# A change to a kernel

A Trainium2 kernel in Tile. Each change is traced through the code before it is run; then its result is given, and at the end why.

## The inputs

From the reference program:

~~~python
D_MODEL = 1024
BATCH = 1
SEQ = 1024
DEPTH = 2
HEAD_DIM = 64
ROT_DIM = HEAD_DIM // 4
ROPE_THETA = 500000.0
A_HEADS = (D_MODEL // 2) // (2 * HEAD_DIM)
B_HEADS = (D_MODEL // 2) // HEAD_DIM
KV_LORA = D_MODEL // 4
IDX_HEADS = 4
IDX_DIM = 64
TOPK_MAX = 256
QBLOCK = 128
C_WIDTH = D_MODEL // 2
CONV_W = 3
POOL_WINDOWS = (2, 4, 8, 16)
POOL_WIDTH = D_MODEL // 2
POOL_GROUP = POOL_WIDTH // len(POOL_WINDOWS)
MEM_LEN = 256
X_HEADS = 4
X_HEAD_DIM = D_MODEL // 8
D_FF = 4 * D_MODEL
EPS = 1e-6
N_EVEN = (DEPTH + 1) // 2
N_ODD = DEPTH // 2
EVEN_SPLITS = (A_HEADS * 2 * HEAD_DIM, A_HEADS * 2 * HEAD_DIM, A_HEADS * 2 * HEAD_DIM,
               B_HEADS * HEAD_DIM, KV_LORA, IDX_HEADS * IDX_DIM, IDX_DIM, IDX_HEADS)
EVEN_IN = sum(EVEN_SPLITS)
ODD_SPLITS = (C_WIDTH, C_WIDTH, C_WIDTH, POOL_WIDTH)
ODD_IN = sum(ODD_SPLITS)
kernel_name = 'hybrid_diff_dsa_conv_pool_trunk'
~~~

The reference program's inputs, by name, type and shape:

~~~text
x: float32 [1, 1024, 1024]
mem: float32 [1, 256, 1024]
positions: int32 [1, 1024]
g_mix: float32 [2, 1024]
g_xattn: float32 [2, 1024]
g_mem: float32 [2, 1024]
g_mlp: float32 [2, 1024]
wq_x: float32 [2, 1024, 512]
wkv_x: float32 [2, 1024, 1024]
gq_x: float32 [2, 128]
gk_x: float32 [2, 128]
wo_x: float32 [2, 512, 1024]
w_up: float32 [2, 1024, 4096]
w_down: float32 [2, 4096, 1024]
w_in_e: float32 [1, 1024, 2628]
gq_a: float32 [1, 64]
gk_a: float32 [1, 64]
lam_q1: float32 [1, 64]
lam_k1: float32 [1, 64]
lam_q2: float32 [1, 64]
lam_k2: float32 [1, 64]
g_sub_a: float32 [1, 128]
g_kv_b: float32 [1, 256]
w_kv_up_b: float32 [1, 256, 1024]
gq_b: float32 [1, 64]
gk_b: float32 [1, 64]
g_kidx: float32 [1, 64]
w_out_e: float32 [1, 1024, 1024]
w_in_o: float32 [1, 1024, 2048]
conv_w: float32 [1, 3, 512]
w_pool: float32 [1, 4, 128, 128]
pool_scale: float32 [1, 512]
w_out_o: float32 [1, 1024, 1024]
~~~

## The kernel

This version passes the check below. Parts that the changes do not touch are left out, as marked.

~~~python
from contextlib import ExitStack
import numpy as np
import concourse.bass as bass
import concourse.tile as tile
from concourse import mybir
from concourse.masks import make_identity
F32 = mybir.dt.float32
F32R = mybir.dt.float32r
BF = mybir.dt.bfloat16
I32 = mybir.dt.int32
AF = mybir.ActivationFunctionType
ALU = mybir.AluOpType
AX = mybir.AxisListType
PSUM = bass.MemoryType.PSUM
DRAM = bass.MemoryType.DRAM
P = 128
D = 1024
S = 1024
NC = D // P
NT = S // P
HW_ = 512
EPS = 1e-6
TOPK = 256
NEG = -1e30
BIG = 3.0e38
LAM_INIT = 0.8 - 0.6 * float(np.exp(-0.3 * 0))
INV = [float(v) for v in (np.float32(500000.0) ** (-np.arange(0, 16, 2, dtype=np.float32) / np.float32(16.0))).astype(np.float32)]
EXT = [max(256, (t + 1) * P) for t in range(NT)]
EOFF = [sum(EXT[:t]) for t in range(NT + 1)]
SOFF = [sum(EXT[2:t]) for t in range(2, NT + 1)]
def drain(gen):
    for _ in gen:
        pass
def weave(side, filler, each=None):
    owed = 0.0
    for want in side:
        owed += want if each is None else each
        while owed > 0:
            v = next(filler, None)
            if v is None:
                break
            owed -= v
def body(tc, x, mem, positions, g_mix, g_xattn, g_mem, g_mlp, wq_x, wkv_x, gq_x, gk_x,
         wo_x, w_up, w_down, w_in_e, gq_a, gk_a, lam_q1, lam_k1, lam_q2, lam_k2,
         g_sub_a, g_kv_b, w_kv_up_b, gq_b, gk_b, g_kidx, w_out_e, w_in_o, conv_w,
         w_pool, pool_scale, w_out_o, out, dbg=None):
    nc = tc.nc
    act = nc.scalar.activation
    V = nc.vector
    G = nc.gpsimd
    dbg = dbg or {}
    def tap(name, ap):
        if name in dbg:
            nc.gpsimd.dma_start(dbg[name], ap)
    top = ExitStack()
    def pool(name, space=None, st=top, bufs=1, **kw):
        if space is not None:
            kw["space"] = space
        return st.enter_context(tc.tile_pool(name=name, bufs=bufs, **kw))
    cp = pool("const")
    dr = pool("dram", DRAM)
    auxp = pool("aux")
    def aux(name, dt=F32):
        return auxp.tile([P, 1040], dt, name=name, tag="aux", bufs=8)
    nc.scalar.preload_act_table_set("natural_log_exp_and_others")
    ident = cp.tile([P, P], F32, name="ident")
    make_identity(nc, ident)
    ones_d = cp.tile([P, P], F32, name="ones_d")
    G.memset(ones_d, 1.0 / D)
    ones_h = cp.tile([P, P], F32, name="ones_h")
    G.memset(ones_h, 1.0 / P)
    epst = cp.tile([P, 1], F32, name="epst")
    G.memset(epst, EPS)
    grow = cp.tile([P, P], F32, name="grow")
    G.memset(grow, 0.0)
    gat = {}
    row = 0
    for nm, ap in (("g_mix", g_mix), ("g_xattn", g_xattn), ("g_mem", g_mem), ("g_mlp", g_mlp),
                   ("conv_w", conv_w.rearrange("o i c -> (o i) c")), ("pool_scale", pool_scale),
                   ("gq_x", gq_x), ("gk_x", gk_x), ("g_kv_b", g_kv_b), ("g_sub_a", g_sub_a)):
# ... lines 81 to 85 left out
    gcol = cp.tile([P, P], F32, name="gcol")
    def gc(nm, i):
        j = gat[nm] + i
        return gcol[:, j:j + 1]
    def split(src, H, L, scale=None, E=None):
        if scale is None:
            act(H, src, AF.Copy)
            (E or V).tensor_sub(L, src, H.bitcast(F32))
        else:
            act(H, src, AF.Copy, scale=scale)
            V.scalar_tensor_tensor(L, src, scale, H.bitcast(F32), op0=ALU.mult, op1=ALU.subtract)
    def zero(o, like):
        V.tensor_scalar(o, like, BIG, 0.0, op0=ALU.is_gt, op1=ALU.mult)
    def mm3(ps, a, b, first, last):
        (aH, aL), (bH, bL) = a, b
        nc.tensor.matmul(ps, aH, bH, start=first, stop=False)
        nc.tensor.matmul(ps, aH, bL, start=False, stop=False)
        nc.tensor.matmul(ps, aL, bH, start=False, stop=last)
    def newton(o, v, y, t, eps):
        V.scalar_tensor_tensor(t, v, eps, y, op0=ALU.add, op1=ALU.mult)
        V.scalar_tensor_tensor(t, t, -0.5, y, op0=ALU.mult, op1=ALU.mult)
        V.scalar_tensor_tensor(o, t, 1.5, y, op0=ALU.add, op1=ALU.mult)
    def rsqrt(o, ms, y, t, scale=1.0):
        if scale != 1.0:
            V.tensor_scalar(ms, ms, scale, None, op0=ALU.mult)
        act(y, ms, AF.Ln, bias=epst)
        act(y, y, AF.Exp, scale=-0.5)
        newton(o, ms, y, t, EPS)
    xTd = dr.tile([NC, P, S], F32, name="xTd")
    qkvd = dr.tile([S, 8, 3, P], F32, name="qkvd")
    mkvd = dr.tile([2, 2, P, 1024], F32, name="mkvd")
    def mk_w(st, n):
        wp = pool("wp", st=st)
        def wunit(src, a, b, name, E=None):
            raw = wp.tile([P, 1024], F32, name=name + "r", tag="wr", bufs=2)
            nc.sync.dma_start(raw[:, :a * b].rearrange("p (a b) -> p a b", a=a), src)
            H = wp.tile([P, 1024], F32R, name=name + "h", tag="wh", bufs=n)
            L = wp.tile([P, 1024], F32R, name=name + "l", tag="wl", bufs=n)
            split(raw[:, :a * b], H[:, :a * b], L[:, :a * b], E=E)
            return (H[:, :a * b].rearrange("p (a b) -> p a b", a=a),
                    L[:, :a * b].rearrange("p (a b) -> p a b", a=a))
        return wunit
    def kcols(w, c0, n):
        return w.rearrange("(c p) n -> p c n", p=P)[:, :, c0:c0 + n]
    att = ExitStack()
    ap_ = pool("att", st=att)
    bias = ap_.tile([P, EOFF[NT]], BF, name="bias")
    fq = ap_.tile([P, NT, 16], F32, name="fq")
    nfq = ap_.tile([P, NT, 16], F32, name="nfq")
    fk = ap_.tile([P, NT, 16], F32, name="fk")
    lam = ap_.tile([P, 1], F32, name="lam")
    tri = ap_.tile([P, 256], BF, name="tri")
    identb = ap_.tile([P, P], BF, name="identb")
    V.tensor_copy(identb, ident)
    G.memset(tri, 0.0)
    G.affine_select(tri[:, :P], tri[:, :P], pattern=[[-1, P]], compare_op=ALU.is_ge, fill=NEG, base=0,
# ... lines 142 to 149 left out
    psp = pool("ps1", PSUM, st=p1)
    wunit = mk_w(p1, 4)
    def mm(name):
        return psp.tile([P, 512], F32, name=name, tag="mm", bufs=8)
    def op(name):
        return opp.tile([P, HW_], F32R, name=name, tag="op", bufs=32)
    def tmp(name, dt=F32):
        return lp.tile([P, 512], dt, name=name, tag="tmp", bufs=4)
    def sm(name, shape):
        return lp.tile(shape, F32, name=name, tag=name)
    xs = []
    for t in range(NT):
        xt = aux(f"x{t}")
        nc.sync.dma_start(xt[:, :D], x[0, t * P:(t + 1) * P, :])
        xs.append(xt)
        if t == 3:
            widx = [wunit(kcols(w_in_e[0], 2304, 324)[:, k0:k1, :], k1 - k0, 324, "wi", V)
                    for k0, k1 in ((0, 3), (3, 6), (6, 8))]
    pg = mm("pg")
    nc.tensor.transpose(pg[:, :P], grow, ident)
    V.tensor_copy(gcol, pg[:, :P])
# ... lines 171 to 176 left out
    def prep_x(hf):
        for c in range(NC):
            ps = mm("xtp")
            for i in range(4):
                nc.tensor.transpose(ps[:, i * P:(i + 1) * P], xs[4 * hf + i][:, c * P:(c + 1) * P], ident)
            H, L = op("xgH"), op("xgL")
            split(ps, H, L, gc("g_mix", c))
            xg[hf][c] = (H, L)
            xc = tmp("xc")
            if c % 2:
                V.tensor_copy(xc, ps)
            else:
                act(xc, ps, AF.Copy)
            nc.sync.dma_start(xTd[c, :, hf * HW_:(hf + 1) * HW_], xc)
            yield 0.5
    def stat_x(hf):
        for t in range(4 * hf, 4 * hf + 4):
            jk = lp.tile([P, 1024], BF, name="junk", tag="junk", bufs=1)
            act(jk, xs[t][:, :D], AF.Square, accum_out=ssq[:, t:t + 1])
        sl = slice(4 * hf, 4 * hf + 4)
        rsqrt(r[:, sl], ssq[:, sl], ry[:, sl], rt[:, sl], 1.0 / D)
        V.tensor_scalar(r16[:, sl], r[:, sl], 1.0 / 16.0, None, op0=ALU.mult)
    drain(prep_x(0))
    stat_x(0)
    cosT = lp.tile([P, NT, 8], F32, name="cosT")
    sinT = lp.tile([P, NT, 8], F32, name="sinT")
    posi = lp.tile([P, NT], I32, name="posi")
# ... lines 204 to 206 left out
    ang = lp.tile([P, NT, 8], F32, name="ang", tag="qky", bufs=4)
    for i in range(8):
        V.tensor_scalar(ang[:, :, i], posf, INV[i], None, op0=ALU.mult)
    nn = lp.tile([P, NT, 8], F32, name="nn", tag="qky", bufs=4)
    rr = lp.tile([P, NT, 8], F32, name="rr", tag="qky", bufs=4)
# ... lines 212 to 215 left out
    MAGIC = 12582912.0
    V.tensor_scalar(nn, ang, float(1 / (2 * np.pi)), None, op0=ALU.mult)
    V.tensor_scalar(nn, nn, MAGIC, None, op0=ALU.add)
    V.tensor_scalar(nn, nn, MAGIC, None, op0=ALU.subtract)
    for cc, src in ((c1, ang), (c2, rr), (c3, rr), (c4, rr)):
        V.scalar_tensor_tensor(rr, nn, -cc, src, op0=ALU.mult, op1=ALU.add)
    V.tensor_scalar(rr, rr, 0.5, None, op0=ALU.mult)
    r2 = lp.tile([P, NT, 8], F32, name="r2", tag="qky", bufs=4)
    V.tensor_mul(r2, rr, rr)
    def horner(o, cs):
        V.tensor_scalar(o, r2, cs[-1], cs[-2], op0=ALU.mult, op1=ALU.add)
        for cc in cs[-3::-1]:
            V.tensor_mul(o, o, r2)
            V.tensor_scalar(o, o, cc, None, op0=ALU.add)
    fac = [1.0]
    for i in range(1, 16):
        fac.append(fac[-1] * i)
    horner(nn, [(-1.0) ** i / fac[2 * i + 1] for i in range(7)])
    V.tensor_mul(nn, nn, rr)
    horner(rr, [(-1.0) ** i / fac[2 * i] for i in range(8)])
    V.scalar_tensor_tensor(sinT, nn, 2.0, rr, op0=ALU.mult, op1=ALU.mult)
    V.scalar_tensor_tensor(cosT, nn, -2.0, nn, op0=ALU.mult, op1=ALU.mult)
    V.tensor_scalar(cosT, cosT, 1.0, None, op0=ALU.add)
    def grow_bc(ap, n, nm, **kw):
        t_ = lp.tile([P, n], F32, name=nm, **kw)
        nc.scalar.dma_start(t_, ap.to_broadcast([P, n]))
        return t_
    gqa = grow_bc(gq_a, 64, "gqa")
    gka = grow_bc(gk_a, 64, "gka")
    gqb = grow_bc(gq_b, 64, "gqb")
    gkb = grow_bc(gk_b, 64, "gkb")
# ... lines 247 to 258 left out
    V.tensor_scalar(lam, lam, LAM_INIT, None, op0=ALU.add)
    def rope(E, v, t0, nt, nh, tag):
# ... lines 261 to 267 left out
        else:
            ts_ = [lp.tile([P, n], F32, name=f"rp{i}", tag=f"rp{i}", bufs=2) for i in range(4)]
# ... lines 270 to 276 left out
    idxs = lp.tile([P, NT, 324], F32, name="idxs")
    def idx_proj(ts_):
        for t in ts_:
            ps = mm("pidx")
            hf, i = divmod(t, 4)
            sl = slice(i * P, (i + 1) * P)
            for c in range(NC):
                H, L = xg[hf][c]
                wH, wL = widx[c // 3]
                mm3(ps[:, :324], (H[:, sl], L[:, sl]), (wH[:, c % 3, :], wL[:, c % 3, :]), c == 0, c == NC - 1)
            act(idxs[:, t, :320], ps[:, :320], AF.Copy, scale=r[:, t:t + 1])
            act(idxs[:, t, 320:324], ps[:, 320:324], AF.Copy, scale=r16[:, t:t + 1])
            yield 3.3
# ... lines 290 to 297 left out
    def idx_fin(hf):
        sl = slice(4 * hf, 4 * hf + 4)
        kiv = idxs[:, sl, 256:320]
        ksq = tmp("ksq")[:, :256].rearrange("p (a b) -> p a b", a=4)
        act(ksq, kiv, AF.Square)
        V.tensor_reduce(ki_ms[:, sl], ksq, axis=AX.X, op=ALU.add)
        rsqrt(kf[:, sl], ki_ms[:, sl], ry[:, sl], rt[:, sl], 1.0 / 64)
        V.tensor_mul(kiv, kiv, kf[:, sl, None].to_broadcast([P, 4, 64]))
        V.tensor_mul(kiv, kiv, gki[:, None, :].to_broadcast([P, 4, 64]))
        rope(V, idxs[:, sl, :320].rearrange("p t (h e) -> p t h e", e=64), 4 * hf, 4, 5, "i")
        act(kis[:, sl, :64], kiv, AF.Copy)
        V.tensor_sub(kis[:, sl, 64:], kiv, kis[:, sl, :64].bitcast(F32))
    def kit(hf):
        ps = mm("kitp")
        for i in range(4):
            nc.tensor.transpose(ps[:, i * P:(i + 1) * P], kis[:, 4 * hf + i, :].bitcast(F32), ident)
        V.tensor_copy(kiT[:, hf * 512:(hf + 1) * 512], ps)
# ... lines 315 to 323 left out
    isc = lp.tile([P, SOFF[-1]], F32, name="isc")
    def iview(t):
        return isc[:, SOFF[t - 2]:SOFF[t - 2] + EXT[t]]
    NS = NT - 2
# ... lines 328 to 331 left out
    bits = lp.tile([P, NS], I32, name="bits")
    cand = lp.tile([P, NS], I32, name="cand")
    keep = lp.tile([P, NS], I32, name="keep")
# ... lines 335 to 339 left out
    def jnk():
        return lp.tile([P, 1024], BF, name="junk", tag="junk", bufs=1)
    DV = [i for i in range(NS) if i % 2]
    AC = [i for i in range(NS) if i % 2 == 0]
    COL = {i: k for k, i in enumerate(DV + AC)}
    ND = len(DV)
    jact = lp.tile([P, 896], BF, name="jact")
    kact = sm("kact", [P, NS])
    def topk():
        qTs = {}
        def q_prep(t):
            qs = lp.tile([P, 4, 192], F32R, name="qis", tag="qis", bufs=2)
            qv = idxs[:, t, :256].rearrange("p (h e) -> p h e", h=4)
            act(qs[:, :, 0:64], qv, AF.Copy)
            V.tensor_sub(qs[:, :, 64:128], qv, qs[:, :, 0:64].bitcast(F32))
            act(qs[:, :, 128:192], qv, AF.Copy)
            qTs[t] = (qs, aux("qiT", F32R))
        def q_tr(t):
            qs, qT = qTs[t]
            for j in range(2):
                ps = mm("qitp")
                for h in range(4):
                    nc.tensor.transpose(ps[:, h * P:(h + 1) * P], qs[:, h, 64 * j:64 * j + 128].bitcast(F32), ident)
                if j:
                    V.tensor_copy(qT[:, j * 512:(j + 1) * 512], ps)
                else:
                    act(qT[:, j * 512:(j + 1) * 512], ps, AF.Copy)
        q_prep(2)
        q_prep(3)
        yield 1.
        kit(1)
        q_tr(2)
        yield 1.
        for t in range(2, NT):
            i = t - 2
            qs, qT = qTs[t]
            ext = EXT[t]
            for k0 in range(0, ext, 512):
                kn = min(512, ext - k0)
                m0 = min(k0, ext - 256) if kn < 256 else k0
                mn = max(kn, 256)
                dst = iview(t)[:, k0:k0 + kn]
                for h in range(4):
                    ps = mm("isc")
                    for j in range(2):
                        nc.tensor.matmul(ps[:, :mn], qT[:, j * 512 + h * P:j * 512 + (h + 1) * P],
# ... lines 386 to 389 left out
                    if h == 0:
                        V.tensor_scalar(dst, rl[:, :kn], wi, None, op0=ALU.mult)
                    else:
                        V.scalar_tensor_tensor(dst, rl[:, :kn], wi, dst, op0=ALU.mult, op1=ALU.add)
                    if h == 1 and k0 == 0:
                        if t + 1 < NT:
                            q_tr(t + 1)
                        if t + 2 < NT:
                            q_prep(t + 2)
                    yield 0.6
            dg = iview(t)[:, t * P:(t + 1) * P]
            G.affine_select(dg, dg, pattern=[[-1, P]], compare_op=ALU.is_ge, fill=-BIG / 3, base=0,
                            channel_multiplier=1)
        tap("isc", isc)
        yield 1.
        for i in range(NS):
            c = COL[i]
# ... lines 407 to 409 left out
            G.memset(kact[:, c:c + 1], float(EXT[i + 2] + 1))
            yield 1.
        V.tensor_scalar(sgn, cnt, float(TOPK), None, op0=ALU.is_lt)
        V.tensor_mul(krow, sgn, kext)
        V.tensor_scalar(krow, krow, float(TOPK), None, op0=ALU.add)
        V.tensor_scalar(sgn, sgn, -2.0, 1.0, op0=ALU.mult, op1=ALU.add)
        V.scalar_tensor_tensor(kact, krow, -2.0, kact, op0=ALU.mult, op1=ALU.add)
        for i in range(NS):
            c = COL[i]
            E = G if i % 2 else V
            E.tensor_scalar(iview(i + 2), iview(i + 2), sgn[:, c:c + 1], 1.0, op0=ALU.mult, op1=ALU.mult)
            yield 0.6
        for b in range(30, -1, -1):
            V.tensor_scalar(cand, bits, 1 << b, None, op0=ALU.bitwise_or)
# ... lines 424 to 428 left out
            for i in DV:
                c = COL[i]
                V.tensor_scalar(jnk()[:, :EXT[i + 2]], iview(i + 2), cf_[:, c:c + 1], None,
                                op0=ALU.is_ge, op1=ALU.add, accum_out=cnt[:, c:c + 1])
            yield 4.2
            V.tensor_tensor(keep[:, :ND], cnt[:, :ND], krow[:, :ND], op=ALU.is_ge)
            V.tensor_tensor(keep[:, ND:], cnt[:, ND:], kact[:, ND:], op=ALU.is_le)
            V.copy_predicated(bits, keep, cand)
        thr = bits.bitcast(F32)
        for i in AC:
            c = COL[i]
            t = i + 2
            ext = EXT[t]
            far = aux("far")[:, :ext]
            V.tensor_scalar(far, iview(t), thr[:, c:c + 1], BIG, op0=ALU.is_lt, op1=ALU.mult)
            V.tensor_tensor_reduce(far, far, iview(t), op0=ALU.add, op1=ALU.min, scale=1.0, scalar=BIG,
                                   accum_out=xthr[:, c:c + 1])
            yield 1.5
        V.tensor_copy(xthr[:, :ND], thr[:, :ND])
        V.tensor_mul(xthr, xthr, sgn)
        for i in range(NS):
# ... lines 450 to 453 left out
            E = G if i % 2 else V
            E.tensor_scalar(v, v, sgn[:, c:c + 1], 1.0, op0=ALU.mult, op1=ALU.mult)
            yield 0.6
        for i in range(NS):
            t = i + 2
            c = COL[i]
            ext = EXT[t]
            v = iview(t)
            th = xthr[:, c:c + 1]
            gt = aux("gt")[:, :ext]
            eq = aux("eq")[:, :ext]
            cu = aux("cu")[:, :ext]
            V.tensor_scalar(gt, v, th, None, op0=ALU.is_gt, op1=ALU.add, accum_out=cnt[:, c:c + 1])
            V.tensor_scalar(eq, v, th, None, op0=ALU.is_equal)
            V.tensor_tensor_scan(cu, eq, eq, 0.0, op0=ALU.add, op1=ALU.bypass)
            yield 1.5
            V.tensor_scalar(need[:, c:c + 1], cnt[:, c:c + 1], -1.0, float(TOPK), op0=ALU.mult, op1=ALU.add)
            V.scalar_tensor_tensor(eq, cu, need[:, c:c + 1], eq, op0=ALU.is_le, op1=ALU.mult)
            V.scalar_tensor_tensor(gt, gt, -1.0, eq, op0=ALU.add, op1=ALU.add)
            yield 1.5
            act(bias[:, EOFF[t]:EOFF[t] + ext], gt, AF.Copy, scale=-NEG)
            yield 0.5
        tap("bias", bias)
    def w_in(c0, name):
        return lambda: [wunit(kcols(w_in_e[0], c0, 256)[:, 4 * i:4 * i + 4, :], 4, 256, name, G) for i in range(2)]
    def proj(w, name, evac):
        for t in range(NT):
            hf, i = divmod(t, 4)
            sl = slice(i * P, (i + 1) * P)
            ps = mm(name)[:, :256]
            for c in range(NC):
                H, L = xg[hf][c]
                wH, wL = w[c // 4]
                mm3(ps, (H[:, sl], L[:, sl]), (wH[:, c % 4, :], wL[:, c % 4, :]), c == 0, c == NC - 1)
            evac(ps, t)
            yield 2.6
    my = sm("my", [P, NT, 4])
    mt = sm("mt", [P, NT, 4])
    mf = sm("mf", [P, NT, 4])
    def qk_block(mmf, g, j, tabs, h0, scl):
        def run(w):
            ms = lp.tile([P, NT, 4], F32, name="msq", tag="msq", bufs=2)
            def evac(ps, t):
                pv = ps.rearrange("p (h e) -> p h e", h=4)
                sq = lp.tile([P, 4, 64], F32, name="sq", tag="sq", bufs=2)
                if scl:
                    act(sq, pv, AF.Square, scale=r[:, t:t + 1])
                else:
                    act(sq, pv, AF.Square)
                y = lp.tile([P, 4, 64], F32, name="qky", tag="qky", bufs=4)
                V.tensor_mul(y, pv, g[:, None, :].to_broadcast([P, 4, 64]))
                V.tensor_reduce(ms[:, t, :], sq, axis=AX.X, op=ALU.add)
                rope(G, y[:, None, :, :], t, 1, 4, "q")
                nc.sync.dma_start(qkvd[t * P:(t + 1) * P, h0 // 2:h0 // 2 + 2, j, :],
                                    y.rearrange("p (a b) e -> p a (b e)", a=2))
            yield from mmf(w, evac)
            rsqrt(mf, ms, my, mt, 1.0 / 64)
            for tab, k in tabs:
                if scl:
                    V.scalar_tensor_tensor(tab[:, :, h0:h0 + 4], mf, k, r[:, :, None].to_broadcast([P, NT, 4]),
                                           op0=ALU.mult, op1=ALU.mult)
                else:
                    V.tensor_scalar(tab[:, :, h0:h0 + 4], mf, k, None, op0=ALU.mult)
        return run
    def v_block(mmf, u0, scl):
        def run(w):
            def evac(ps, t):
                y = lp.tile([P, 256], F32, name="vy", tag="qky", bufs=4)
                if scl:
                    act(y, ps, AF.Copy, scale=r[:, t:t + 1])
                else:
                    act(y, ps, AF.Copy)
                nc.sync.dma_start(qkvd[t * P:(t + 1) * P, u0:u0 + 2, 2, :],
                                    y.rearrange("p (a b) -> p a b", a=2))
            yield from mmf(w, evac)
        return run
    cms = sm("cms", [P, NT])
    cf = sm("cf", [P, NT])
    cy = sm("cy", [P, NT])
    ct = sm("ct", [P, NT])
    ckT = []
    def ck_block(w):
        ckT.extend([(aux(f"ckH{i}", F32R), aux(f"ckL{i}", F32R)) for i in range(2)])
        todo = []
        def ck_tr():
            t, ck = todo.pop(0)
            ps2 = mm("cktp")
            for j in range(2):
                nc.tensor.transpose(ps2[:, j * P:(j + 1) * P], ck[:, j * P:(j + 1) * P], ident)
            for j in range(2):
                split(ps2[:, j * P:(j + 1) * P], ckT[j][0][:, t * P:(t + 1) * P],
                      ckT[j][1][:, t * P:(t + 1) * P], gc("g_kv_b", j))
        def evac(ps, t):
            ck = lp.tile([P, 256], F32, name="ck", tag="ck", bufs=2)
            act(ck, ps, AF.Copy, scale=r[:, t:t + 1])
            jk = lp.tile([P, 256], F32, name="ckj", tag="sq", bufs=2)
            act(jk, ck, AF.Square, accum_out=cms[:, t:t + 1])
            sl = slice(t, t + 1)
            rsqrt(cf[:, sl], cms[:, sl], cy[:, sl], ct[:, sl], 1.0 / 256)
            V.tensor_scalar(ck, ck, cf[:, sl], None, op0=ALU.mult)
            todo.append((t, ck))
            if t:
                ck_tr()
        yield from proj(w, "pck", evac)
        ck_tr()
    def w_kv(c0, name):
        return lambda: wunit(w_kv_up_b[0].rearrange("(c p) n -> p c n", p=P)[:, :, c0:c0 + 256], 2, 256, name, G)
    def kvproj(w, evac):
        for t in range(NT):
            sl = slice(t * P, (t + 1) * P)
            ps = mm("pkv")[:, :256]
            for j in range(2):
                mm3(ps, (ckT[j][0][:, sl], ckT[j][1][:, sl]), (w[0][:, j, :], w[1][:, j, :]), j == 0, j == 1)
            evac(ps, t)
            yield 0.65
    mnat = []
    def mem_load():
        for i in range(2):
            mt_ = aux(f"mem{i}")
            nc.sync.dma_start(mt_[:, :D], mem[0, i * P:(i + 1) * P, :])
            act(jnk(), mt_[:, :D], AF.Square, accum_out=cms[:, i:i + 1])
            mnat.append(mt_)
        rsqrt(cf[:, 0:2], cms[:, 0:2], cy[:, 0:2], ct[:, 0:2], 1.0 / D)
        for i in range(2):
            V.tensor_scalar(mnat[i][:, :D], mnat[i][:, :D], cf[:, i:i + 1], None, op0=ALU.mult)
    mos = [[], []]
    def mem_tr(l):
        mo = mos[l]
        for c in range(0, NC, 2):
            ps = mm("memtp")
            for d_ in range(2):
                for i in range(2):
                    nc.tensor.transpose(ps[:, (2 * d_ + i) * P:(2 * d_ + i + 1) * P],
                                        mnat[i][:, (c + d_) * P:(c + d_ + 1) * P], ident)
            H, L = op("mH"), op("mL")
            for d_ in range(2):
                s_ = slice(256 * d_, 256 * d_ + 256)
                split(ps[:, s_], H[:, s_], L[:, s_], gc("g_mem", l * NC + c + d_))
                mo.append((H[:, s_], L[:, s_]))
    def w_mk(l, h):
        return lambda: wunit(kcols(wkv_x[l], h * P, P), NC, P, "wk", G)
    def w_mv(l, n):
        return lambda: [wunit(kcols(wkv_x[l], 512 + n * 256, 256)[:, 4 * i:4 * i + 4, :], 4, 256, "wv", G)
                        for i in range(2)]
    mtail = []
    def mk_block(l, h):
        def run(w):
            if h == 0 and l == 0:
                mem_load()
                mem_tr(0)
            mo = mos[l]
            ps = mm("mk")[:, :256]
            for c in range(NC):
                mm3(ps, (w[0][:, c, :], w[1][:, c, :]), mo[c], c == 0, c == NC - 1)
            kk = lp.tile([P, 256], F32, name="mkk", tag="qky", bufs=4)
            sq = lp.tile([P, 256], F32, name="mks", tag="qky", bufs=4)
            act(kk, ps, AF.Copy)
            act(sq, ps, AF.Square)
            def tail():
                pm = mm("mkm")[:, :256]
                nc.tensor.matmul(pm, ones_h, sq, start=True, stop=True)
                y = tmp("mky")[:, :256]
                t2 = tmp("mkt")[:, :256]
                rsqrt(sq, pm, y, t2)
                V.scalar_tensor_tensor(kk, kk, gc("gk_x", l), sq, op0=ALU.mult, op1=ALU.mult)
                nc.sync.dma_start(mkvd[l, 0, :, h * 256:(h + 1) * 256], kk)
            while mtail:
                mtail.pop(0)()
            mtail.append(tail)
            yield 2.6
        return run
    def mv_block(l, n):
        def run(w):
            while mtail:
                mtail.pop(0)()
            if n == 1 and l == 0:
                mem_tr(1)
            mo = mos[l]
            for i in range(2):
                ps = mm("mv")[:, :256]
                for c in range(NC):
                    H, L = mo[c]
                    sl = slice(i * P, (i + 1) * P)
                    mm3(ps, (H[:, sl], L[:, sl]), (w[c // 4][0][:, c % 4, :], w[c // 4][1][:, c % 4, :]),
                        c == 0, c == NC - 1)
                vv = tmp("mvv")[:, :256]
                act(vv, ps, AF.Copy)
                nc.sync.dma_start(mkvd[l, 1, :, i * 512 + n * 256:i * 512 + (n + 1) * 256], vv)
                yield 2.6
        return run
    QT = [(fq, 0.125), (nfq, -0.125)]
    KT = [(fk, 1.0)]
    def pj(name):
        return lambda w, ev: proj(w, name, ev)
    blocks = []
    for u in range(2):
        blocks += [(w_in(u * 256, "qa"), qk_block(pj("pqa"), gqa, 0, QT, 4 * u, True)),
                   (w_in(512 + u * 256, "ka"), qk_block(pj("pka"), gka, 1, KT, 4 * u, True)),
                   (w_in(1024 + u * 256, "va"), v_block(pj("pva"), 2 * u, True))]
    blocks += [(w_in(2048, "ck"), ck_block)]
    for u in range(2):
        blocks += [(w_in(1536 + u * 256, "qb"), qk_block(pj("pqb"), gqb, 0, QT, 8 + 4 * u, True))]
    for u in range(2):
        blocks += [(w_kv(u * 256, "kb"), qk_block(kvproj, gkb, 1, KT, 8 + 4 * u, False)),
                   (w_kv(512 + u * 256, "vb"), v_block(kvproj, 4 + 2 * u, False))]
    for l in range(2):
        blocks += [(w_mk(l, h), mk_block(l, h)) for h in range(4)]
        blocks += [(w_mv(l, n), mv_block(l, n)) for n in range(2)]
    def all_blocks():
        w = blocks[0][0]()
        for n, (_, run) in enumerate(blocks):
            nw = blocks[n + 1][0]() if n + 1 < len(blocks) else None
            yield from run(w)
            w = nw
    ab = all_blocks()
    weave(topk(), ab)
    drain(ab)
    while mtail:
        mtail.pop(0)()
    tap("fq", fq)
    tap("fk", fk)
    p1.close()
    p2 = ExitStack()
    up = pool("p2", st=p2, reuse_waits="tile")
    psp2 = pool("ps2", PSUM, st=p2)
    def pm2(name):
        return psp2.tile([P, 512], F32, name=name, tag="mm", bufs=4)
    units = {}
    mix = []
    toks = []
    pairs_ = iter([(u, pr) for u in range(8) for pr in range(4)])
    def load():
        u, pr = next(pairs_, (None, None))
        if u is not None:
            tk = up.tile([P, 2, 3, P], F32, name="tok", tag="tok", bufs=3)
            nc.sync.dma_start(tk.rearrange("p t j e -> p t (j e)"),
                              qkvd[pr * 256:(pr + 1) * 256, u].rearrange("(t p) j e -> p t (j e)", p=P))
            toks.append(tk)
    load()
    load()
    def prep(u):
        isA = u < 4
        U = units[u] = dict(q={})
        U["k"] = [up.tile([P, S], F32R, name="kT", tag="kT", bufs=4) for _ in range(2)]
        vw = [P, NT, P] if isA else [P, NT, 4, 64]
        U["v"] = tuple(up.tile(vw, F32R, name=nm, tag=nm, bufs=2) for nm in ("vH", "vL"))
        for pr in range(4):
            tk = toks.pop(0)
            load()
            qv = tk[:, :, 0, :].rearrange("p t (h e) -> p t h e", h=2)
            kv = tk[:, :, 1, :].rearrange("p t (h e) -> p t h e", h=2)
            ks = up.tile([P, 2, 2, P], F32R, name="ks", tag="ks", bufs=2)
            G.tensor_mul(kv, kv, fk[:, 2 * pr:2 * pr + 2, 2 * u:2 * u + 2][:, :, :, None].to_broadcast([P, 2, 2, 64]))
            act(ks[:, :, :, 0:64], kv, AF.Copy)
            G.tensor_sub(ks[:, :, :, 64:128], kv, ks[:, :, :, 0:64].bitcast(F32))
            qs = up.tile([P, 2, 2, 192], F32R, name="qs", tag="qs", bufs=2)
            act(qs[:, :, :, 0:64], qv, AF.Copy)
# ... lines 711 to 713 left out
            vH, vL = U["v"]
            ts_ = slice(2 * pr, 2 * pr + 2)
            if isA:
                act(vH[:, ts_, :], vv, AF.Copy)
                V.tensor_sub(vL[:, ts_, :], vv, vH[:, ts_, :].bitcast(F32))
            else:
                v4 = vv.rearrange("p t (h e) -> p t h e", h=2)
                for q_ in (vH, vL):
                    zero(q_[:, ts_, 1:3, :], v4)
                act(vH[:, ts_, 0:4:3, :], v4, AF.Copy)
                V.tensor_sub(vL[:, ts_, 0:4:3, :], v4, vH[:, ts_, 0:4:3, :].bitcast(F32))
            yield
            ps = pm2("ktp")
            for c in range(2):
# ... lines 728 to 731 left out
            for i in range(2):
# ... lines 733 to 738 left out
                qT = up.tile([P, 4, P], F32R, name="qT", tag="qT", bufs=10)
                U["q"][t] = qT
                if i:
                    V.tensor_copy(qT.rearrange("p a b -> p (a b)"), ps)
                else:
                    act(qT.rearrange("p a b -> p (a b)"), ps, AF.Copy)
            yield
    steps = [(u, t) for u in range(8) for t in range(NT)]
    st_ = {}
    def scores(i, c):
# ... lines 749 to 751 left out
        if c == 0:
            st_[i] = dict(p=[], mx=up.tile([P, 2], F32, name="mx", tag="mx", bufs=4),
                          nb=up.tile([P, 2], F32, name="nb", tag="nb", bufs=4),
                          su=up.tile([P, 2], F32, name="su", tag="su", bufs=4), src=[])
        T = st_[i]
        ps = psp2.tile([P, 1024], F32, name="lg", tag="lg", bufs=2)
        qT, kT = units[u]["q"][t], units[u]["k"][c]
        for k0 in range(0, ext, 512):
# ... lines 760 to 764 left out
            if masked:
                w = 256 if t == 0 else P
                nc.tensor.matmul(ps[:, ext - w:ext], identb, tri[:, :w], start=False, stop=True)
        pt = up.tile([P, 1024], F32, name="p", tag="p", bufs=6)
        mx = T["mx"][:, c:c + 1]
        if isA:
            V.tensor_reduce(mx, ps[:, :ext], axis=AX.X, op=ALU.max)
            T["src"].append(ps)
        else:
            V.tensor_tensor_reduce(pt[:, :ext], ps[:, :ext], bias[:, EOFF[t]:EOFF[t] + ext], op0=ALU.add, op1=ALU.max,
                                   scale=1.0, scalar=-3e38, accum_out=mx)
            T["src"].append(pt)
        T["p"].append(pt)
        hd = 2 * u + c
        V.tensor_mul(T["nb"][:, c:c + 1], mx, nfq[:, t, hd:hd + 1])
    def exps(i, c):
        u, t = steps[i]
        T, ext, hd = st_[i], EXT[t], 2 * u + c
        act(T["p"][c][:, :ext], T["src"][c][:, :ext], AF.Exp, bias=T["nb"][:, c:c + 1], scale=fq[:, t, hd:hd + 1],
            accum_out=T["su"][:, c:c + 1])
    def norms(i):
        u, t = steps[i]
        T, ext = st_[i], EXT[t]
        ri = T["su"]
        V.reciprocal(ri, ri)
        p0, p1_ = T["p"]
        if u < 4:
            G.tensor_scalar(p0[:, :ext], p0[:, :ext], ri[:, 0:1], 1.0, op0=ALU.mult, op1=ALU.mult)
            V.tensor_scalar(ri[:, 1:2], ri[:, 1:2], lam, -1.0, op0=ALU.mult, op1=ALU.mult)
        else:
            for c, p_ in enumerate(T["p"]):
                G.tensor_scalar(p_[:, :ext], p_[:, :ext], ri[:, c:c + 1], 1.0, op0=ALU.mult, op1=ALU.mult)
    def combine(i):
        u, t = steps[i]
        T, ext = st_[i], EXT[t]
        if u < 4:
            p0, p1_ = T["p"]
            V.scalar_tensor_tensor(p0[:, :ext], p1_[:, :ext], T["su"][:, 1:2], p0[:, :ext],
                                   op0=ALU.mult, op1=ALU.add)
    PT = {}
    def groups(i):
        u, t = steps[i]
        return [(h, k0) for h in range(1 if u < 4 else 2) for k0 in range(0, t + 1, 4)]
    def transp(i, h, k0):
# ... lines 809 to 812 left out
        if key not in PT:
            PT[key] = tuple(up.tile([P, 4, 256], F32R, name=nm, tag="PT", bufs=12) for nm in ("PH", "PL"))
# ... lines 815 to 818 left out
        ps = pm2("ptp")
# ... lines 820 to 824 left out
    def values(i):
# ... lines 826 to 842 left out
        if isA:
            scr = up.tile([P, 3, 256], F32, name="scr", tag="tok", bufs=3)
            sq, y, t2 = scr[:, 0, :], scr[:, 1, :], scr[:, 2, :]
            G.tensor_mul(sq, dst, dst)
            def fin():
                pn = pm2("an")[:, :256]
                nc.tensor.matmul(pn, ones_h, sq, start=True, stop=True)
                rsqrt(sq, pn, y, t2)
                V.tensor_scalar(sq, sq, 1.0 - LAM_INIT, None, op0=ALU.mult)
                V.scalar_tensor_tensor(dst, dst, gc("g_sub_a", 0), sq, op0=ALU.mult, op1=ALU.mult)
# ... lines 853 to 856 left out
    NSTEP = len(steps)
# ... lines 858 to 895 left out
    wunit = mk_w(top, 4)
    def mm(name):
        return psp3.tile([P, 512], F32, name=name, tag="mm", bufs=8)
    def op(name):
        return opp3.tile([P, HW_], F32R, name=name, tag="op", bufs=32)
    def tmp(name, dt=F32):
        return lp3.tile([P, 512], dt, name=name, tag="tmp", bufs=5)
    hs = [slice(0, HW_), slice(HW_, S)]
    xT = []
    for c in range(NC):
        t_ = xp.tile([P, S], F32, name=f"xT{c}")
        nc.sync.dma_start(t_, xTd[c])
        xT.append(t_)
    class Stage:
        def __init__(self, gain, row):
            self.gain, self.row = gain, row
            self.xg = [[None] * NC for _ in range(2)]
            self.rb = [None, None]
            self.acc = [None, None]
        def chunk(self, hf, c):
            src = xT[c][:, hs[hf]]
            H, L = op("xgH"), op("xgL")
            split(src, H, L, gc(self.gain, self.row * NC + c))
            self.xg[hf][c] = (H, L)
            if c == 0:
                self.acc[hf] = lp3.tile([P, HW_], F32, name="acc", tag="acc", bufs=2)
# ... lines 922 to 926 left out
            if c == NC - 1:
                ps = mm("ms")
                nc.tensor.matmul(ps, ones_d, self.acc[hf], start=True, stop=True)
                rb = lp3.tile([P, HW_], F32, name="rb", tag="rb", bufs=2)
# ... lines 931 to 933 left out
    def out_proj(wsrc, opnd, K, nxt, ncol):
        per = ncol // P
        ws = {}
        def wl(n):
            g = n // per
            if g not in ws:
                kk = 1024 // ncol
                ws[g] = [wunit(kcols(wsrc, g * ncol, ncol)[:, i * kk:(i + 1) * kk, :], min(K, kk), ncol, "wo")
                         for i in range((K + kk - 1) // kk)]
            kk = 1024 // ncol
            return lambda k: tuple(z[:, k % kk, (n % per) * P:(n % per + 1) * P] for z in ws[g][k // kk])
# ... lines 945 to 954 left out
    for hf in range(2):
        for c in range(NC):
            H, L = op("mxH"), op("mxL")
# ... lines 958 to 963 left out
    def cross(l, s, nxt):
# ... lines 965 to 968 left out
        kH = xp_.tile([P, 1024], F32R, name="mkH", tag="mkH")
        kL = xp_.tile([P, 1024], F32R, name="mkL", tag="mkL")
# ... lines 971 to 973 left out
        vH = xp_.tile([P, 1024], F32R, name="mvH", tag="mvH")
        vL = xp_.tile([P, 1024], F32R, name="mvL", tag="mvL")
# ... lines 976 to 979 left out
        for hf in range(2):
            qn = []
            for h in range(4):
# ... lines 983 to 994 left out
                HL = aux("qHL", F32R)
                split(q, HL[:, :512], HL[:, 512:1024])
                qn.append(HL)
            PT = [[(op("PH"), op("PL")) for _ in range(2)] for _ in range(4)] if False else None
            PT = [[None, None] for _ in range(4)]
# ... lines 1000 to 1002 left out
            for t in range(4):
                pr = aux("xp")
                mx = lp3.tile([P, 4], F32, name="xmx", tag="xmx", bufs=2)
                su = lp3.tile([P, 4], F32, name="xsu", tag="xsu", bufs=2)
# ... lines 1007 to 1031 left out
            for h in range(4):
# ... lines 1033 to 1036 left out
                H, L = op("oH"), op("oL")
# ... lines 1038 to 1040 left out
        out_proj(wo_x[l], o, 4, nxt, 256)
    def pairs(ngroup, first, second, add, nxt):
        pend = first(0)
        for g in range(ngroup):
# ... lines 1045 to 1056 left out
    def mlp(l, s, nxt):
        def first(g):
            w = [wunit(kcols(w_up[l], g * 256 + i * P, P), NC, P, "wu") for i in range(2)]
            ops = [[None, None], [None, None]]
            for hf in range(2):
                for i in range(2):
# ... lines 1063 to 1068 left out
                    HL = aux("uHL", F32R)
# ... lines 1070 to 1082 left out
    rec = cp.tile([P, 16], F32, name="rec")
    G.iota(rec, pattern=[[1, 16]], base=1, channel_multiplier=0, allow_small_or_imprecise_dtypes=True)
    V.reciprocal(rec, rec)
    odd = ExitStack()
    oddp = pool("odd", st=odd)
    pads = [oddp.tile([P, 1040], F32, name=f"pad{i}") for i in range(3)]
    def lin_chunk(c0, name, evac):
        w = wunit(kcols(w_in_o[0], c0, P), NC, P, name)
        for hf in range(2):
            ps = mm(name)
            for c in range(NC):
                mm3(ps, (w[0][:, c, :], w[1][:, c, :]), s3.xg[hf][c], c == 0, c == NC - 1)
            evac(hf, ps)
    def conv_chunk(j):
        u = pads[j % 3]
        def e1(hf, ps):
            if hf == 0:
                zero(u[:, 0:16], ps[:, 0:16])
            V.tensor_mul(u[:, 16 + hf * 512:528 + hf * 512], ps, s3.rb[hf])
        def e2(hf, ps):
            sl = u[:, 16 + hf * 512:528 + hf * 512]
            h_ = tmp("hc")
            V.tensor_mul(h_, ps, s3.rb[hf])
            G.tensor_mul(sl, sl, h_)
        lin_chunk(512 + j * P, "gc", e1)
        lin_chunk(1024 + j * P, "hc", e2)
        res = [None, None]
        def e3(hf, ps):
            b = 16 + hf * 512
            g_ = tmp("gb")
            V.tensor_mul(g_, ps, s3.rb[hf])
            cv = tmp("cv")
            act(cv, u[:, b:b + 512], AF.Copy, scale=gc("conv_w", 8 + j))
            V.scalar_tensor_tensor(cv, u[:, b - 1:b + 511], gc("conv_w", 4 + j), cv, op0=ALU.mult, op1=ALU.add)
            V.scalar_tensor_tensor(cv, u[:, b - 2:b + 510], gc("conv_w", j), cv, op0=ALU.mult, op1=ALU.add)
            G.tensor_mul(cv, cv, g_)
            HL = aux("cHL", F32R)
            split(cv, HL[:, :512], HL[:, 512:1024])
            res[hf] = (HL[:, :512], HL[:, 512:1024])
        lin_chunk(j * P, "gb", e3)
        return res
    def pool_chunk(g):
        z = pads[0]
        def e(hf, ps):
            if hf == 0:
                zero(z[:, 0:16], ps[:, 0:16])
            V.tensor_mul(z[:, 16 + hf * 512:528 + hf * 512], ps, s3.rb[hf])
# ... lines 1130 to 1138 left out
        hd = lp3.tile([P, 16], F32, name="phd", tag="phd")
# ... lines 1140 to 1142 left out
        V.tensor_sub(cur[:, 16:1040], cur[:, 16:1040], z[:, 16:1040])
        wpl = wunit(w_pool[0, g].rearrange("p (a n) -> p a n", a=1), 1, P, "wpl")
        res = []
        for hf in range(2):
            HL = aux("pHL", F32R)
            split(cur[:, 16 + hf * 512:528 + hf * 512], HL[:, :512], HL[:, 512:1024])
            ps = mm("pool")
            mm3(ps, (wpl[0][:, 0, :], wpl[1][:, 0, :]), (HL[:, :512], HL[:, 512:1024]), True, True)
            HL2 = aux("dHL", F32R)
            split(ps, HL2[:, :512], HL2[:, 512:1024], gc("pool_scale", g))
            res.append((HL2[:, :512], HL2[:, 512:1024]))
        return res
    def odd_first(g):
        r_ = []
        for i in range(2):
            j = (2 * g + i) % 4
            r_.append(conv_chunk(j) if g < 2 else pool_chunk(j))
        ops = [[r_[0][hf], r_[1][hf]] for hf in range(2)]
        return ops, [w_out_o[0, (2 * g + i) * P:(2 * g + i + 1) * P, :].rearrange("p (a n) -> p a n", a=1)
                     for i in range(2)]
# ... lines 1163 to 1171 left out
    def finish(hf, c):
        ps = mm("fin")
        for i in range(4):
            nc.tensor.transpose(ps[:, i * P:(i + 1) * P], xT[c][:, hf * 512 + i * P:hf * 512 + (i + 1) * P], ident)
        o_ = tmp("fo")
        act(o_, ps, AF.Copy)
        nc.sync.dma_start(out[0, hf * 512:(hf + 1) * 512, c * P:(c + 1) * P].rearrange("(t p) d -> p t d", p=P),
                          o_.rearrange("p (t d) -> p t d", t=4))
    mlp(1, s5, finish)
    top.close()
_INS = ['x', 'mem', 'positions', 'g_mix', 'g_xattn', 'g_mem', 'g_mlp', 'wq_x', 'wkv_x', 'gq_x', 'gk_x',
        'wo_x', 'w_up', 'w_down', 'w_in_e', 'gq_a', 'gk_a', 'lam_q1', 'lam_k1', 'lam_q2', 'lam_k2',
        'g_sub_a', 'g_kv_b', 'w_kv_up_b', 'gq_b', 'gk_b', 'g_kidx', 'w_out_e', 'w_in_o', 'conv_w',
        'w_pool', 'pool_scale', 'w_out_o']
def kernel(**inputs):
    import concourse.bacc as _bacc
    from concourse.bass_utils import run_bass_kernel_spmd as _run
    nc = _bacc.Bacc("TRN2", target_bir_lowering=False, num_devices=1)
    arrays, args = {}, []
    for name in _INS:
        a = np.ascontiguousarray(inputs[name])
        arrays[f"in_{name}_dram"] = a
        args.append(nc.dram_tensor(f"in_{name}_dram", a.shape, mybir.dt.from_np(a.dtype), kind="ExternalInput").ap())
    args.append(nc.dram_tensor("out_0_dram", (1, S, D), F32, kind="ExternalOutput").ap())
    with tile.TileContext(nc) as tc:
        body(tc, *args)
    r = _run(nc, [arrays], core_ids=[0])
    return r.results[0]["out_0_dram"]
~~~

## The check

Each version is built for the chip and then run in the instruction-level simulator with its race detector on. The run must end, and the outputs must be finite and agree with the reference within bounds. A version can fail by a data race, a semaphore race, a deadlock, NaN or inf, wrong values, a read of memory that it has not written, or a refusal by the build. The simulator fills memory that was never written with NaN and refuses most reads of bytes that still belong to an earlier tile. Tile gives a tile its slot at its first write; tiles of one tag take their slots in the order in which the code first writes them, while other ready work may be reordered; a deadlock over slots is found when the kernel is built.

## Change 1, to the kernel above

~~~diff
--- before.py
+++ after.py
@@ -475,7 +475,7 @@
             yield 0.5
         tap("bias", bias)
     def w_in(c0, name):
-        return lambda: [wunit(kcols(w_in_e[0], c0, 256)[:, 4 * i:4 * i + 4, :], 4, 256, name, G) for i in range(2)]
+        return lambda E: [wunit(kcols(w_in_e[0], c0, 256)[:, 4 * i:4 * i + 4, :], 4, 256, name, E) for i in range(2)]
     def proj(w, name, evac):
         for t in range(NT):
             hf, i = divmod(t, 4)
@@ -556,16 +556,24 @@
                 ck_tr()
         yield from proj(w, "pck", evac)
         ck_tr()
-    def w_kv(c0, name):
-        return lambda: wunit(w_kv_up_b[0].rearrange("(c p) n -> p c n", p=P)[:, :, c0:c0 + 256], 2, 256, name, G)
-    def kvproj(w, evac):
-        for t in range(NT):
-            sl = slice(t * P, (t + 1) * P)
-            ps = mm("pkv")[:, :256]
-            for j in range(2):
-                mm3(ps, (ckT[j][0][:, sl], ckT[j][1][:, sl]), (w[0][:, j, :], w[1][:, j, :]), j == 0, j == 1)
-            evac(ps, t)
-            yield 0.65
+    kvw = []
+    def kv_load():
+        for j in range(2):
+            wr, H, L = aux("kvr"), aux("kvH", F32R), aux("kvL", F32R)
+            nc.sync.dma_start(wr[:, :D], w_kv_up_b[0, j * P:(j + 1) * P, :])
+            split(wr[:, :D], H[:, :D], L[:, :D])
+            kvw.append((H, L))
+    def kvproj(c0):
+        def f(_, evac):
+            for t in range(NT):
+                sl = slice(t * P, (t + 1) * P)
+                ps = mm("pkv")[:, :256]
+                for j in range(2):
+                    mm3(ps, (ckT[j][0][:, sl], ckT[j][1][:, sl]), tuple(z[:, c0:c0 + 256] for z in kvw[j]),
+                        j == 0, j == 1)
+                evac(ps, t)
+                yield 0.65
+        return f
     mnat = []
     def mem_load():
         for i in range(2):
@@ -579,22 +587,24 @@
     mos = [[], []]
     def mem_tr(l):
         mo = mos[l]
+        big = [(aux("mH", F32R), aux("mL", F32R)) for _ in range(2)]
         for c in range(0, NC, 2):
             ps = mm("memtp")
             for d_ in range(2):
                 for i in range(2):
                     nc.tensor.transpose(ps[:, (2 * d_ + i) * P:(2 * d_ + i + 1) * P],
                                         mnat[i][:, (c + d_) * P:(c + d_ + 1) * P], ident)
-            H, L = op("mH"), op("mL")
+            H, L = big[c // 4]
             for d_ in range(2):
                 s_ = slice(256 * d_, 256 * d_ + 256)
-                split(ps[:, s_], H[:, s_], L[:, s_], gc("g_mem", l * NC + c + d_))
-                mo.append((H[:, s_], L[:, s_]))
+                o_ = slice(256 * ((c + d_) % 4), 256 * ((c + d_) % 4) + 256)
+                split(ps[:, s_], H[:, o_], L[:, o_], gc("g_mem", l * NC + c + d_))
+                mo.append((H[:, o_], L[:, o_]))
     def w_mk(l, h):
-        return lambda: wunit(kcols(wkv_x[l], h * P, P), NC, P, "wk", G)
+        return lambda E: wunit(kcols(wkv_x[l], h * P, P), NC, P, "wk", E)
     def w_mv(l, n):
-        return lambda: [wunit(kcols(wkv_x[l], 512 + n * 256, 256)[:, 4 * i:4 * i + 4, :], 4, 256, "wv", G)
-                        for i in range(2)]
+        return lambda E: [wunit(kcols(wkv_x[l], 512 + n * 256, 256)[:, 4 * i:4 * i + 4, :], 4, 256, "wv", E)
+                          for i in range(2)]
     mtail = []
     def mk_block(l, h):
         def run(w):
@@ -645,29 +655,39 @@
     KT = [(fk, 1.0)]
     def pj(name):
         return lambda w, ev: proj(w, name, ev)
-    blocks = []
+    qa = [(w_in(u * 256, "qa"), qk_block(pj("pqa"), gqa, 0, QT, 4 * u, True)) for u in range(2)]
+    ka = [(w_in(512 + u * 256, "ka"), qk_block(pj("pka"), gka, 1, KT, 4 * u, True)) for u in range(2)]
+    va = [(w_in(1024 + u * 256, "va"), v_block(pj("pva"), 2 * u, True)) for u in range(2)]
+    qb = [(w_in(1536 + u * 256, "qb"), qk_block(pj("pqb"), gqb, 0, QT, 8 + 4 * u, True)) for u in range(2)]
+    ck = [(w_in(2048, "ck"), ck_block)]
+    kvs = []
     for u in range(2):
-        blocks += [(w_in(u * 256, "qa"), qk_block(pj("pqa"), gqa, 0, QT, 4 * u, True)),
-                   (w_in(512 + u * 256, "ka"), qk_block(pj("pka"), gka, 1, KT, 4 * u, True)),
-                   (w_in(1024 + u * 256, "va"), v_block(pj("pva"), 2 * u, True))]
-    blocks += [(w_in(2048, "ck"), ck_block)]
-    for u in range(2):
-        blocks += [(w_in(1536 + u * 256, "qb"), qk_block(pj("pqb"), gqb, 0, QT, 8 + 4 * u, True))]
-    for u in range(2):
-        blocks += [(w_kv(u * 256, "kb"), qk_block(kvproj, gkb, 1, KT, 8 + 4 * u, False)),
-                   (w_kv(512 + u * 256, "vb"), v_block(kvproj, 4 + 2 * u, False))]
+        kvs += [qk_block(kvproj(u * 256), gkb, 1, KT, 8 + 4 * u, False),
+                v_block(kvproj(512 + u * 256), 4 + 2 * u, False)]
+    mems = []
     for l in range(2):
-        blocks += [(w_mk(l, h), mk_block(l, h)) for h in range(4)]
-        blocks += [(w_mv(l, n), mv_block(l, n)) for n in range(2)]
+        mems += [(w_mk(l, h), mk_block(l, h)) for h in range(4)]
+        mems += [(w_mv(l, n), mv_block(l, n)) for n in range(2)]
+    early = va + mems + ck + qa
+    late = ka + qb
     def all_blocks():
-        w = blocks[0][0]()
+        blocks = early + late
+        w = blocks[0][0](G)
         for n, (_, run) in enumerate(blocks):
-            nw = blocks[n + 1][0]() if n + 1 < len(blocks) else None
+            nw = blocks[n + 1][0](G if n + 1 < len(early) else V) if n + 1 < len(blocks) else None
             yield from run(w)
+            if n == len(early) - 1:
+                yield None
             w = nw
+    def all_kv():
+        for run in kvs:
+            yield from run(None)
     ab = all_blocks()
-    weave(topk(), ab)
-    drain(ab)
+    first = iter(lambda: next(ab), None)
+    weave(topk(), first)
+    drain(first)
+    kv_load()
+    weave((0.65 for _ in ab), all_kv())
     while mtail:
         mtail.pop(0)()
     tap("fq", fq)
~~~

### Trace

1. The diff, hunk by hunk.
 - `w_in` now takes `E`, the engine for the low-part subtraction; tags `wr`, `wh`, `wl`.
 - `w_kv` is removed. `kv_load` adds six tiles of tag `aux` (`kvr`, `kvH`, `kvL` for j = 0, 1), and `kvproj(c0)` reads slices of `kvw[j]`.
 - `mem_tr` takes four `aux` tiles (`big`) instead of eight tiles of tag `op`; the slices become `o_`.
 - `w_mk` and `w_mv` take `E`.
 - The block list is reordered: `early = va + mems + ck + qa`, `late = ka + qb`. `all_blocks` yields `None` after early. `kv_load()` runs next, then late is woven with `all_kv`.

2. Is `E` legal and correctly passed? Every entry of `blocks` is called as `blocks[n][0](G)` or with V. Both engines read and write SBUF operands `raw`, `H` and `L` there. `w_kv`, the only one of these closures that is not given the parameter, no longer exists. Legal.

3. Does the `None` protocol lose work? `first = iter(lambda: next(ab), None)` ends at the bare `yield None`, which comes after block 17 of early: va 2, mems 12, ck 1, qa 2. By then `nw` for late block 0 has been built, and `w = nw` runs on resumption. Topk and `drain(first)` therefore finish early completely. The run-time values are all floats, so no early stop arises.

4. Does the second weave finish `all_kv`? Late has 4 blocks of 8 yields, so the side gives 32 values of 0.65. Each trip takes `owed` from 0 to 0.65, one `next` returns 0.65, and `owed` returns to 0 exactly. The kv side has 4 runs of 8 yields, also 32. The code behind a k run (`rsqrt`, `tabs`) executes when the next run is entered. The last run is a `v_block`, whose evac precedes its yield, with nothing behind it. No store is lost.

5. `mem_tr` indices. For c = 0, 2 the pair is `big[0]`, for c = 4, 6 it is `big[1]`. With c + d_ = 0..3 the slices start at 0, 256, 512, 768, and 4..7 repeat them in `big[1]`. The last slice ends at 1024, inside 1040 columns. `mo[c]` stays a 256-wide pair in order c. The consumers `mo[c]` and `H[:, sl]` see the same shape as before.

6. Slots of `aux` at `mem_tr(1)`: `aux` has `bufs=8`, 1040 fp32 each. It is called at the start of `mv_block(0, 1)`, before that block reads `mos[0]`. Live: mem 2, mos[0] 4, and then the new 4. Is ten too many? The transposes that read `mnat` write `mm` tiles (8 slots, 4 needed) and need no `aux` slot, so both mem tiles can be released first. That leaves 4 + 4 = 8. The topk tiles `qiT`, `far`, `gt`, `eq`, `cu` share the tag too. The matmuls of `mv_block(0, 1)` on `mos[0]` need only weights and two `mm` slots, so they could go ahead and free four more. This place is tight, part of topk is left out, and a cycle is not proven here.

7. Slots while ck runs. mos[1] dies with `mv_block(1, 1)`, which precedes ck. Then `ckT` holds 4 slots, and topk has 4 for `gt`, `eq`, `cu` and one more. Each `gt` is freed by `act(bias..., gt)`, so those three turn over. That works.

8. How long do the four `ckT` tiles live? `ckT.extend([(aux(f"ckH{i}", F32R), aux(f"ckL{i}", F32R)) for i in range(2)])` gives ckH0, ckL0, ckH1, ckL1. They are read by `kvproj` in `(ckT[j][0][:, sl], ckT[j][1][:, sl])` for j = 0, 1, in all four kv runs. No ckT tile can be released until the last kv run's matmuls are done.

9. `kv_load` by hand, giving each tile a slot at its first write, with all older topk tiles assumed already released (the best case):
 - Start: ckH0, ckL0, ckH1, ckL1. 4 held.
 - j = 0: the DMA writes kvr0 (5). `act(H, src, AF.Copy)` writes kvH0 (6). `tensor_sub(L, src, H)` writes kvL0 (7). kvr0 then has no further reader and can be released, so 6 remain.
 - j = 1: the DMA writes kvr1 (7). The `act` writes kvH1 (8). The next instruction is `tensor_sub(L, src, H.bitcast(F32))`, the first write of kvL1, which needs a ninth slot.

10. Can one of the eight holders be released before kvL1 is written?
 - kvr1: its last reader is that same `tensor_sub`, with `src = wr[:, :D]`. The release depends on all accessors, so it comes after the instruction that waits for the slot.
 - kvH1: the same subtraction reads it, and all of `kvproj` does too.
 - kvH0, kvL0: all four kv runs read them; the first run's accumulation for t = 0 already takes j = 1 with `kvw[1]`, in which kvL1 stands.
 - ckH0, ckL0, ckH1, ckL1: held by the later runs, as in step 8. Their matmuls at j = 1 need kvL1, and later `pkv` tiles have to follow in the 8 `mm` slots that only finished groups give back.
 So every holder waits, directly or through `kvproj`, on the write of kvL1.

11. Could reordering rescue it? Running the j = 0 matmuls of the first few t early does not finish reading any of these tiles: each is read for 8 values of t in four runs, and `mm` has 8 banks. Delaying the `kvr1` load does not help either, since the subtraction needs kvr1, kvH1 and kvL1 at once. The minimum at that instruction is 4 + 2 + 3 = 9 against 8.

12. The other new accesses: `kvw[j]` slices reach at most 512 + 256 + 256 = 1024, inside D. The `wr` DMA writes 1024 columns and only these are read. PSUM groups start at j == 0 and stop at j == 1 within one `mm` tile. No unordered or unwritten access is seen.

13. Weighing. Step 6 is a possible tightness only. Steps 9 to 11 give a cycle on every schedule, decided on printed lines: nine tiles must be live at once in a tag of eight. The forecast is a slot deadlock, found when the kernel is built, at the first write of the second `kvL`.

Verdict before the run: it deadlocks (chance of passing: 3 in 100).

### Result

The version deadlocked.

~~~text
DeadlockException: Deadlock detected!
Tile qbh_4472 (needed by I-4474, InstActivation from kernel.py::92) is waiting for a slot of tag 'wh' of pool 'wp' (bufs=4); all of that tag's slots are held by kah_3381, kah_3387, kah_3939, kah_3945.
Tile qbr_4905 (needed by I-4906, InstDMACopy from kernel.py::121) is waiting for a slot of tag 'wr' of pool 'wp' (bufs=2); all of that tag's slots are held by qbr_4470, qbr_4476.
Tile kvL_3933 (needed by I-3936, InstTensorTensor from kernel.py::93) is waiting for a slot of tag 'aux' of pool 'aux' (bufs=8); all of that tag's slots are held by ckH0_2552, ckH1_2554, ckL0_2553, ckL1_2555, kvH_3926, kvH_3932, kvL_3927, kvr_3931.
Tile pkv_4248 (needed by I-4249, InstMatmult from kernel.py::101) is waiting for a slot of tag 'mm' of pool 'ps1' (bufs=8); all of that tag's slots are held by pka_4015, pka_4079, pka_4143, pka_4207, pkv_3992, pkv_4056, pkv_4120, pkv_4184.
If the tiles on a line above must be live at the same time, raise bufs= for their tag or give some of them another tag.
  line 1216, in kernel: with tile.TileContext(nc) as tc:
~~~

## Trying a fix

Steps 9 to 11 found it: kvL_3933 waits on tag `aux` (bufs=8), held by four `ckT` tiles, kvH_3926, kvL_3927, kvH_3932 and kvr_3931. A repair can take the raw weights out of `aux`; the short-lived `tmp` tag can carry them by halves.

~~~diff
--- before.py
+++ after.py
@@ -560,7 +560,9 @@
     def kv_load():
         for j in range(2):
-            wr, H, L = aux("kvr"), aux("kvH", F32R), aux("kvL", F32R)
-            nc.sync.dma_start(wr[:, :D], w_kv_up_b[0, j * P:(j + 1) * P, :])
-            split(wr[:, :D], H[:, :D], L[:, :D])
+            H, L = aux("kvH", F32R), aux("kvL", F32R)
+            for k0 in range(0, D, 512):
+                wr = tmp("kvr")
+                nc.sync.dma_start(wr, w_kv_up_b[0, j * P:(j + 1) * P, k0:k0 + 512])
+                split(wr, H[:, k0:k0 + 512], L[:, k0:k0 + 512])
             kvw.append((H, L))
     def kvproj(c0):
~~~

During `kvproj` the tag `aux` now holds four `ckT` tiles and four weight tiles, exactly 8, and no printed phase-one code after `kv_load` takes another. Each raw half in `tmp` is released after its subtraction, so its four slots turn over, and no pool grows. The waits on `wh`, `wr` and `mm` trace back to the missing `kvL`. The woven late blocks share `msq` and `qky`, whose tiles end in order; a race hidden behind the build failure remains a small risk. Chance of passing: 88 in 100.

The patched version passed the check.

The run confirms that eight `aux` slots suffice once the raw halves use `tmp`, and the check found no second fault behind the deadlock; the patched version was not run on a chip. The patch removes the need for a ninth `aux` tile. It gives up only the single load and split per row block, now two of each on 512 columns, whose raw halves share the four `tmp` slots and may wait for one. The rest of the change stays.

## Why change 1 failed

The deciding rule is Tile's allocation of slots, which the message applies: tiles of one tag that must live together may not exceed its `bufs`. Before the change, `w_kv` went through `wunit`, so the raw weights lay in tag `wr` and the parts in `wh` and `wl`; of the kv weights and `ckT`, only the four `ckT` tiles needed `aux`.

On a chip. The build stops while the instructions are being ordered, so no program exists and nothing reaches a chip.

The trace in hindsight. The forecast was right, by the true cause. Steps 8 to 11 decided it, and the message bears out their count of nine against eight.

Step 6 left the ten `aux` tiles around `mem_tr(1)` open. The message reports no wait there, and the patched version keeps the changed `mem_tr` and passes, so that doubt did not become a fault in this check. Steps 6 and 7 also touch `topk`, partly left out; step 9 avoids that by assuming all its tiles released.

To carry over. When a change moves weights into a shared tag that already holds long-lived tiles, count the slots at each instruction that first writes a tile of that tag, including any source of the tag, such as the raw weights, which that same instruction still reads.
